# A change to a kernel

A Trainium2 kernel in Tile for eight cores. Each change is traced through the code before it is run; then its result is given, and at the end why.

## The reference

~~~python
import jax, jax.numpy as jnp
from jax import lax
import numpy as np
D_MODEL = 1024
BATCH = 1
SEQ = 512
DEPTH = 2
N_META = 16
EXPAND = 2
D_INNER = EXPAND * D_MODEL
N_A = DEPTH // 2
N_B = DEPTH - N_A
GLA_HEADS = 4
GLA_DK_TOTAL = D_INNER // 2
GLA_HEAD_K = GLA_DK_TOTAL // GLA_HEADS
GLA_HEAD_V = D_INNER // GLA_HEADS
GLA_GATE_RANK = 16
GLA_GATE_NORMALIZER = 16.0
GLA_CHUNK = 16
GLA_IN_COLS = 2 * GLA_DK_TOTAL + D_INNER + GLA_GATE_RANK + D_INNER
FOX_HEADS = 16
FOX_HEAD_DIM = D_INNER // FOX_HEADS
FOX_BLOCK = 128
FOX_IN_COLS = 2 * D_INNER
KV_COLS = 2 * D_INNER + FOX_HEADS
RMS_EPS = 1e-6
NEG_INF = -1e30
kernel_name = "gla_fox_yoco_meta_hybrid"
def rmsnorm(x, g):
    xf = x.astype(jnp.float32)
    y = xf * lax.rsqrt(jnp.mean(xf * xf, axis=-1, keepdims=True) + RMS_EPS)
    return (y * g.astype(jnp.float32)).astype(x.dtype)
def gla_chunked(q, k, v, log_a):
    B, L, H, dk = q.shape
    dv = v.shape[-1]
    n_chunks = L // GLA_CHUNK
    def to_chunks(t):
        return t.reshape(B, n_chunks, GLA_CHUNK, H, t.shape[-1]).transpose(1, 0, 3, 2, 4)
    qc, kc, vc, gc = to_chunks(q), to_chunks(k), to_chunks(v), to_chunks(log_a.astype(jnp.float32))
    causal = jnp.tril(jnp.ones((GLA_CHUNK, GLA_CHUNK), dtype=bool))
    def step(S, inp):
        qn, kn, vn, gn = inp
        b = jnp.cumsum(gn, axis=-2)
        b_last = b[..., -1:, :]
        q_dec = qn * jnp.exp(b)
        k_inv = kn * jnp.exp(-b)
        k_rem = kn * jnp.exp(b_last - b)
        attn = jnp.where(causal, jnp.einsum('bhik,bhjk->bhij', q_dec, k_inv), 0.0)
        o = jnp.einsum('bhij,bhjv->bhiv', attn, vn) + jnp.einsum('bhik,bhkv->bhiv', q_dec, S)
        S = jnp.exp(b_last[..., 0, :])[..., None] * S + jnp.einsum('bhjk,bhjv->bhkv', k_rem, vn)
        return S, o
    S0 = jnp.zeros((B, H, dk, dv), jnp.float32)
    _, o = lax.scan(step, S0, (qc, kc, vc, gc))
    return o.transpose(1, 0, 3, 2, 4).reshape(B, L, H, dv).astype(v.dtype)
def gla_layer(h, norm_g, w_in, w_gate_up, b_gate, head_norm_g, w_out):
    B, L, _ = h.shape
    proj = rmsnorm(h, norm_g) @ w_in
    o1 = GLA_DK_TOTAL
    o2 = 2 * GLA_DK_TOTAL
    o3 = o2 + D_INNER
    o4 = o3 + GLA_GATE_RANK
    q, k, v, g_low, r = jnp.split(proj, [o1, o2, o3, o4], axis=-1)
    log_a = jax.nn.log_sigmoid((g_low @ w_gate_up + b_gate).astype(jnp.float32)) / GLA_GATE_NORMALIZER
    q = q.reshape(B, L, GLA_HEADS, GLA_HEAD_K) * (GLA_HEAD_K ** -0.5)
    k = k.reshape(B, L, GLA_HEADS, GLA_HEAD_K)
    v = v.reshape(B, L, GLA_HEADS, GLA_HEAD_V)
    log_a = log_a.reshape(B, L, GLA_HEADS, GLA_HEAD_K)
    o = gla_chunked(q, k, v, log_a)
    o = rmsnorm(o, head_norm_g).reshape(B, L, D_INNER)
    return h + (o * jax.nn.silu(r)) @ w_out
def fox_shared_kv(h, kv_norm_g, w_kv, b_forget):
    B, L, _ = h.shape
    proj = rmsnorm(h, kv_norm_g) @ w_kv
    k, v, f_logit = jnp.split(proj, [D_INNER, 2 * D_INNER], axis=-1)
    k = k.reshape(B, L, FOX_HEADS, FOX_HEAD_DIM).transpose(0, 2, 1, 3)
    v = v.reshape(B, L, FOX_HEADS, FOX_HEAD_DIM).transpose(0, 2, 1, 3)
    log_f = jax.nn.log_sigmoid((f_logit + b_forget).astype(jnp.float32))
    cum = jnp.cumsum(log_f, axis=1).transpose(0, 2, 1)
    return k, v, cum
def fox_layer(h, norm_g, w_in, w_out, k, v, cum):
    B, L, _ = h.shape
    q, r = jnp.split(rmsnorm(h, norm_g) @ w_in, 2, axis=-1)
    q = q.reshape(B, L, FOX_HEADS, FOX_HEAD_DIM).transpose(0, 2, 1, 3) * (FOX_HEAD_DIM ** -0.5)
    bounds = [0, N_META] + list(range(N_META + FOX_BLOCK, L + 1, FOX_BLOCK))
    outs = []
    for start, end in zip(bounds[:-1], bounds[1:]):
        s = jnp.einsum('bhqd,bhkd->bhqk', q[:, :, start:end], k[:, :, :end]).astype(jnp.float32)
        s = s + cum[:, :, start:end, None] - cum[:, :, None, :end]
        causal = jnp.arange(start, end)[:, None] >= jnp.arange(end)[None, :]
        p = jax.nn.softmax(jnp.where(causal, s, NEG_INF), axis=-1)
        outs.append(jnp.einsum('bhqk,bhkd->bhqd', p.astype(v.dtype), v[:, :, :end]))
    o = jnp.concatenate(outs, axis=2).transpose(0, 2, 1, 3).reshape(B, L, D_INNER)
    return h + (o * jax.nn.silu(r)) @ w_out
def setup_float32(seed: int = 0) -> dict:
    key = jax.random.key(0)
    ks = jax.random.split(key, 16)
    f32 = jnp.float32
    nrm = lambda k, shape, scale: jax.random.normal(k, shape, f32) * scale
    return {
        "x": nrm(ks[0], (BATCH, SEQ, D_MODEL), 1.0),
        "meta_tokens": nrm(ks[1], (N_META, D_MODEL), 1.0),
        "norm_g": 1.0 + nrm(ks[2], (DEPTH, D_MODEL), 0.02),
        "gla_w_in": nrm(ks[3], (N_A, D_MODEL, GLA_IN_COLS), D_MODEL ** -0.5),
        "gla_w_gate_up": nrm(ks[4], (N_A, GLA_GATE_RANK, GLA_DK_TOTAL), GLA_GATE_RANK ** -0.5),
        "gla_b_gate": nrm(ks[5], (N_A, GLA_DK_TOTAL), 0.02),
        "gla_head_norm_g": 1.0 + nrm(ks[6], (N_A, GLA_HEAD_V), 0.02),
        "gla_w_out": nrm(ks[7], (N_A, D_INNER, D_MODEL), 0.5 * D_INNER ** -0.5),
        "kv_norm_g": 1.0 + nrm(ks[8], (D_MODEL,), 0.02),
        "fox_w_kv": nrm(ks[9], (D_MODEL, KV_COLS), D_MODEL ** -0.5),
        "fox_b_forget": nrm(ks[10], (FOX_HEADS,), 0.02),
        "fox_w_in": nrm(ks[11], (N_B, D_MODEL, FOX_IN_COLS), D_MODEL ** -0.5),
        "fox_w_out": nrm(ks[12], (N_B, D_INNER, D_MODEL), 0.5 * D_INNER ** -0.5),
        "final_norm_g": 1.0 + nrm(ks[13], (D_MODEL,), 0.02),
    }
def reference_float32(x, meta_tokens, norm_g, gla_w_in, gla_w_gate_up, gla_b_gate, gla_head_norm_g,
              gla_w_out, kv_norm_g, fox_w_kv, fox_b_forget, fox_w_in, fox_w_out, final_norm_g):
    B = x.shape[0]
    meta = jnp.broadcast_to(meta_tokens[None].astype(x.dtype), (B, N_META, D_MODEL))
    h = jnp.concatenate([meta, x], axis=1)
    k_sh = v_sh = cum_sh = None
    for layer in range(DEPTH):
        if layer < N_A:
            h = gla_layer(h, norm_g[layer], gla_w_in[layer], gla_w_gate_up[layer], gla_b_gate[layer],
                          gla_head_norm_g[layer], gla_w_out[layer])
        else:
            if layer == N_A:
                k_sh, v_sh, cum_sh = fox_shared_kv(h, kv_norm_g, fox_w_kv, fox_b_forget)
            j = layer - N_A
            h = fox_layer(h, norm_g[layer], fox_w_in[j], fox_w_out[j], k_sh, v_sh, cum_sh)
    h = rmsnorm(h, final_norm_g)
    return h[:, N_META:]
_drawn_inputs = setup_float32
def setup_float32(seed=0):
    import zlib
    import numpy as np
    out = dict(_drawn_inputs(seed))
    spreads = {}
    factors = {'norm_g': 4.274,
     'gla_b_gate': 8.0,
     'gla_head_norm_g': 8.0,
     'kv_norm_g': 8.0,
     'fox_b_forget': 8.0,
     'final_norm_g': 2.746}
    for name, (base, spread) in spreads.items():
        noise = np.random.default_rng([zlib.crc32(name.encode()), seed]).standard_normal(out[name].shape)
        drawn = base * np.exp(spread * noise) if base else spread * noise
        out[name] = __import__('jax').numpy.asarray(drawn.astype(out[name].dtype))
    for name, factor in factors.items():
        out[name] = (out[name] * factor).astype(out[name].dtype)
    return out
def setup_inputs():
    return {k: jnp.asarray(v).astype(jnp.bfloat16) for k, v in setup_float32(0).items()}
def reference(**inputs):
    out = reference_float32(**{k: v.astype(jnp.float32) for k, v in inputs.items()})
    return jax.tree.map(lambda v: v.astype(jnp.bfloat16), out)
~~~

## The kernel

This version passes the check below. Parts that the changes do not touch are left out, as marked.

~~~python
from contextlib import ExitStack
import numpy as np
import ml_dtypes
import concourse.bass as bass
import concourse.tile as tile
from concourse import mybir
ACT = mybir.ActivationFunctionType
ALU = mybir.AluOpType
BF = mybir.dt.bfloat16
F16 = mybir.dt.float16
F32 = mybir.dt.float32
U16 = mybir.dt.uint16
L = 528
HALF = 264
N = 88
M = 11
EPS = 1e-6
ALL8 = ("core_a", "core_b", "hbm")
HEAD4 = ("core_a", "core_b")
def input_shard_spec():
    return {
        "gla_w_gate_up": (None, None, HEAD4),
        "gla_b_gate": (None, HEAD4),
        "gla_w_out": (None, HEAD4, None),
        "fox_b_forget": (ALL8,),
        "fox_w_out": (None, ALL8, None),
    }
QI, QD, QL32, QL64 = 0, N, 2 * N, 2 * N + 32
KD, KL64, KL32 = 2 * N + 56, 3 * N + 56, 3 * N + 120
ETOT = 3 * N + 152
# ... lines 31 to 47 left out
def _pack(parts, dt):
    off, cols, o = {}, [], 0
    for k, v in parts.items():
        off[k] = (o, v.shape[1])
        o += v.shape[1]
        cols.append(v)
    return off, np.concatenate(cols, 1).astype(dt)
def _consts16():
    te, trem = _tables()
    a = np.arange(N)
    tri = (np.arange(128)[:, None] <= a[None, :]).astype(np.float64)
    return _pack({"te": te, "trem": trem, "id": np.eye(128), "tri": tri}, np.float16)
def _constsbf():
    neg = np.where(np.arange(N)[None, :] > np.arange(128)[:, None], 1e30, 0.0)
    return np.concatenate([np.eye(128), neg], 1).astype(ml_dtypes.bfloat16)
def _half_table():
    t = np.zeros((2, 128, N + 1))
    a = np.arange(N)
    t[1, a, a] = 1.0
    t[0, a[16:], a[16:]] = 1.0
    t[0, N + np.arange(16), np.arange(16)] = 1.0
    t[1, :, N] = 1.0
    return t.reshape(256, N + 1).astype(np.float16)
def _own_table():
    t = np.zeros((8, 128, 2 * M))
    m = np.arange(M)
    for c in range(8):
        t[c, c * M + m, m] = 1.0
        t[c, N + m, M + m] = 1.0
    return t.reshape(1024, 2 * M).astype(ml_dtypes.bfloat16)
def _sel_table():
    t = np.zeros((128, 2 * N))
    p = np.arange(N)
    t[8 + p % 8, p] = 1.0
    t[p[:, None], N + p[None, :]] = p[:, None] // 8 == p[None, :] // 8
    return t.astype(ml_dtypes.bfloat16)
class Plan:
    HOP = 0.17
    def __init__(self, arrivals, resources, fill):
        self.fill = fill
        self.window = 0.25
        self.lean = {"ACT": 0.0, "DVE": 0.0, "POOL": 0.0}
        self.free = {}
        self.time = dict(arrivals)
        self.res = {k: [0.0] * n for k, n in resources.items()}
        self.chains = []
    def add(self, gen, prio, after=0.0):
        self.chains.append([list(prio), gen, after, None, next(gen), (after, None)])
    def start(self, chain):
        engs, durs, deps, acq, rel, sig = chain[4]
        low = 0.0
        base, on = chain[5] if "^" in deps else chain[2:4]
        for d in deps:
            if d == "^":
                continue
            if d.lstrip("?") not in self.time:
                return None
            if d[0] == "?":
                continue
            low = max(low, self.time[d] + self.HOP)
        need = {}
        for a in acq:
            need[a] = need.get(a, 0) + 1
        for a, n in need.items():
            if len(self.res[a]) < n:
                return None
            low = max(low, sorted(self.res[a])[n - 1] + self.HOP)
        best = None
        for eng, dur in zip(engs, durs):
            t = base + (self.HOP if on not in (None, eng) else 0.03 if eng == "PE" else 0.12)
            t = max(t, self.free.get(eng, 0.0), low)
            cost = t + dur + (self.lean[eng] if len(engs) > 1 else 0.0)
            if best is None or cost < best[0]:
                best = (cost, t, eng, dur)
        return best[1:]
    def run(self):
        while self.chains:
            cand = [(self.start(c), i) for i, c in enumerate(self.chains)]
            cand = [(x, i) for x, i in cand if x is not None]
            assert cand, [c[4] for c in self.chains]
            first = min(x[0] for x, i in cand)
            (t, eng, dur), i = min(((x, i) for x, i in cand if x[0] <= first + self.window),
                                   key=lambda x: (self.chains[x[1]][0][0], x[0][0]))
            c = self.chains[i]
            engs, durs, deps, acq, rel, sig = c[4]
            if eng == "PE":
                self.fill(t - self.free.get(eng, 0.0))
            end = t + dur
            self.free[eng] = end
            for a in acq:
                self.res[a].sort()
                self.res[a].pop(0)
            for a in rel:
                a, _, lag = a.partition("@")
                self.res[a].append(end + float(lag or 0))
            for a in sig:
                a, _, lag = a.partition("@")
                self.time[a] = end + float(lag or 0)
            if "^" not in deps:
                c[5] = (c[2], c[3])
            if "^" not in deps or end >= c[2]:
                c[2], c[3] = end, eng
            if len(c[0]) > 1:
                c[0].pop(0)
            try:
                c[4] = c[1].send(eng)
            except StopIteration:
                self.chains.pop(i)
def step(eng, dur, deps="", acq="", rel="", sig=""):
    durs = dur if isinstance(dur, tuple) else (dur,)
    return eng.split("/"), durs, deps.split(), acq.split(), rel.split(), sig.split()
ORDER = []
AFTER = []
SLACK = (0.25, 0.0)
def pe(cols):
    return cols / 1950.0
def kernel(tc, ins, outs):
    nc = tc.nc
    out = outs[0]
    V, S, T, G = nc.vector, nc.scalar, nc.tensor, nc.gpsimd
# ... lines 168 to 174 left out
    with ExitStack() as ctx:
        P = ctx.enter_context(tc.sbuf_pool(name="persist", bufs=1))
        W = ctx.enter_context(tc.sbuf_pool(name="work", bufs=2))
        PS = ctx.enter_context(tc.psum_pool(name="ps", bufs=1))
        def bank(shape, dt=F32):
            return PS.tile(shape, dt, tag="mm", name="mm", bufs=7)
# ... lines 181 to 184 left out
        def q_sync(dst, src):
            nc.sync.dma_start(out=dst, in_=src)
        def wload(dst, src):
            nc.sync.dma_start(out=dst, in_=src.rearrange("(k p) c -> p k c", p=128))
        xt = [P.tile([N + 16, 1024], BF, name="x0"), P.tile([N, 1024], BF, name="x1"), P.tile([N, 1024], BF, name="x2")]
# ... lines 190 to 193 left out
        wk = P.tile([128, 8, 256], BF, name="wk", tag="wk")
        wq = P.tile([128, 8, 256], BF, name="wq", tag="wq")
        wv = P.tile([128, 8, 512], BF, name="wv", tag="wv")
        wr = P.tile([128, 8, 512], BF, name="wr", tag="wr")
        wg = P.tile([128, 8, 16], BF, name="wg")
        rows1 = P.tile([16, 128], BF, name="rows1")
        rows = P.tile([20, 128], BF, name="rows")
        kbf = P.tile([128, 128 + N], BF, name="kbf")
        hsel = P.tile([128, N + 1], F16, name="hsel")
        k16 = P.tile([128, c16.shape[1]], F16, name="k16")
        wup = P.tile([17, 256], BF, name="wup")
        S.dma_start(out=rows1[:], in_=ins["norm_g"][:, :].flatten().rearrange("(k p) -> k p", p=128))
        S.dma_start(out=wup[0:16, :], in_=ins["gla_w_gate_up"][0, :, :])
        S.dma_start(out=wg[:], in_=gw[0, :, 4096:4112].rearrange("(k p) c -> p k c", p=128))
        G.dma_start(out=kbf[:], in_=dbf[:, :])
        G.dma_start(out=wup[16:17, :], in_=ins["gla_b_gate"][:, :])
        q_sync(hsel[:], dhalf[bass.ds(half * 128, 128), :])
        q_sync(xt[1][:], xin[0, bass.ds(half * 264 + 72, N), :])
        wload(wk[:], gw[0, :, bass.ds(head * 256 + 1024, 256)])
        q_sync(xt[2][:], xin[0, bass.ds(half * 264 + 160, N), :])
        wload(wv[:, :, 0:256], gw[0, :, bass.ds(head * 512 + 2048, 256)])
        q_sync(k16[:], d16[:, :])
        wload(wv[:, :, 256:512], gw[0, :, bass.ds(head * 512 + 2304, 256)])
        G.dma_start(out=rows[0:8, :], in_=ins["kv_norm_g"][:].rearrange("(k p) -> k p", p=128))
        G.dma_start(out=rows[8:16, :], in_=ins["final_norm_g"][:].rearrange("(k p) -> k p", p=128))
        G.dma_start(out=rows[16:20, :], in_=ins["gla_head_norm_g"][:, :].flatten().rearrange("(k p) -> k p", p=128))
        wload(wq[:], gw[0, :, bass.ds(head * 256, 256)])
        wload(wr[:, 0:4], gw[0, 0:512, bass.ds(head * 512 + 4112, 512)])
        wload(wr[:, 4:8], gw[0, 512:1024, bass.ds(head * 512 + 4112, 512)])
        voff = cid * 256
        kvw, fw = ins["fox_w_kv"], ins["fox_w_in"]
        w2 = dict((nm, P.tile([128, 8, 256], BF, name="w2" + nm)) for nm in "kq")
        wload(w2["k"][:], kvw[:, bass.ds(voff, 256)])
        wload(w2["q"][:], fw[0, :, bass.ds(voff, 256)])
        w2["v"] = P.tile([128, 8, 258], BF, name="w2v")
        bf_row = P.tile([1, 2], BF, name="bf_row")
        q_sync(bf_row[:], ins["fox_b_forget"][:].rearrange("(o c) -> o c", o=1))
        wo1 = P.tile([128, 4, 1024], BF, name="wo1")
        nc.sync.dma_start(out=wo1[:], in_=ins["gla_w_out"][0, :, :].rearrange("(k p) c -> p k c", p=128))
        wload(w2["v"][:, :, 0:256], kvw[:, bass.ds(voff + 2048, 256)])
        with nc.allow_non_contiguous_dma(reason="two forget columns"):
            wload(w2["v"][:, :, 256:258], kvw[:, bass.ds(cid * 2 + 4096, 2)])
        xo = []
        osel = P.tile([128, 2 * M], BF, name="osel")
        ksel = P.tile([N, 2 * N], BF, name="ksel")
        wo2 = []
        def late_loads():
            yield step("SP", 2.4, "rs21", sig="xo@2.0 ksel@2.2")
            for j in range(2):
                xo.append(P.tile([N + M, 1024], BF, name="xo%d" % j, tag="xo%d" % j))
            xo.append(P.tile([N + M, 1024], BF, name="xo2"))
# ... lines 245 to 253 left out
            w = w2["r"] = P.tile([128, 8, 256], BF, name="w2r")
            wload(w[:], fw[0, :, bass.ds(voff + 2048, 256)])
            yield step("SP", 1.6, "rb00 rb01 rb10 rb11 rb20 rb21", sig="wo2@2.0")
            w = P.tile([128, 2, 1024], BF, name="wo2", tag="wo2")
            wo2.append(w)
            nc.sync.dma_start(out=w[:], in_=ins["fox_w_out"][0, :, :].rearrange("(k p) c -> p k c", p=128))
        def c16v(name, n=None, m=None):
            o, w = o16[name]
            return k16[0:(n or 128), o:o + (m or w)]
        id16 = c16v("id")
        idb = kbf[:, 0:128]
        negm = kbf[:, 128:128 + N]
        ones_bf = P.tile([128, 128], BF, name="ones_bf")
        V.memset(ones_bf[:], 1.0)
        warm = P.tile([128, 256], BF, name="warm")
        V.memset(warm[:], 1.0)
        ones_row = P.tile([1, 128], BF, name="ones_row")
        V.memset(ones_row[:], 1.0)
        epsc = P.tile([128, 1], F32, name="epsc")
        V.memset(epsc[:], EPS)
        epsy = P.tile([128, 1], F32, name="epsy")
        V.memset(epsy[:], EPS / 4096.0)
        wps = PS.tile([128, 512], F32, name="wps")
        def fill(gap):
            cols = int((gap - 0.1) * 1500)
            while cols >= 128:
                c = min(cols, 256)
                T.matmul(wps[:, 0:c], ones_bf[:], warm[:, 0:c], start=True, stop=True)
                cols -= c
        fill(1.3)
        gains = P.tile([128, 36], F32, name="gains")
# ... lines 285 to 287 left out
        ghead = P.tile([128, 4], F32, name="ghead")
        sflag = P.tile([128, 1], F32, name="sflag")
        V.tensor_copy(sflag[:], hsel[:, N:N + 1])
        ktl = []
        gtl = []
        for b in range(3):
            t = P.tile([128, 2, 5, N], BF, name="ktd%d" % b)
            G.memset(t[:], 0.0)
            ktl.append(t)
            t = P.tile([128, N], F16, name="gtx%d" % b)
            V.memset(t[:], 1.0)
            gtl.append(t)
        KT = P.tile([128, 2, L], F16, name="KT")
        QT = P.tile([128, 2, L], F16, name="QT")
        SR = P.tile([128, 2, L], F16, name="SR")
        xv = P.tile([128, 5, 8, N], F16, name="xv", tag="wv")
        XV = [xv[:, t] for t in range(5)] + [P.tile([128, 8, N], F16, name="xv5", tag="xw0")[:]]
        V2 = [P.tile([N, 256], F16, name="V2_%d" % t) for t in range(6)]
        FL = [P.tile([N, 2, 2], F16, name="FL%d" % t) for t in range(6)]
        CB = P.tile([128, 2, L], F32, name="CB", tag="wq")
        h1 = [P.tile([128, 2 * M, 8], F16, name="h1_%d" % j) for j in range(3)]
        rs1 = [P.tile([128, 8, 64], F16, name="rs1_%d" % i) for i in range(2)]
        rs2 = [P.tile([128, 8, 64], F16, name="rs2_%d" % i) for i in range(2)]
        ra = [P.tile([128, 8, 8 * M], F16, name="ra%d" % j) for j in range(3)]
        rb = [P.tile([128, 2, 8, 8, M], F16, name="rb%d" % j) for j in range(3)]
        rc = [P.tile([128, 8, 8 * M], F16, name="rc%d" % t) for t in range(6)]
        rd = [P.tile([N, 8, 128], BF, name="rd%d" % t) for t in range(6)]
        shared = [t[:] for t in rs1 + rs2 + ra + rb + rc + rd]
        cc = ctx.enter_context(
            tc.collective(replica_groups=[list(range(8))], shared_outs=shared, sems=25))
        def send(dst, src, sem, **kw):
            n = cc.remote_dma_broadcast_einops(dst, src, remote_sem=cc.sems[sem], **kw)
            cc.wait_inc(cc.sems[sem], n, acquire=[dst])
        def evac(eng, dst, src, scale=None):
            if eng == "ACT":
                if scale is None:
                    S.copy(dst, src)
                else:
                    S.activation(dst, src, ACT.Copy, scale=scale)
            elif scale is None:
                V.tensor_copy(dst, src)
            else:
                V.tensor_scalar_mul(dst, src, scale)
        def on(e):
            return G if e == "POOL" else V
        def rstd_from(dst, src, n, inv, eps=None):
            S.activation(dst, src, ACT.Ln, bias=epsc[0:n, :] if eps is None else eps, scale=inv)
            S.activation(dst, dst, ACT.Exp, bias=0.0, scale=-0.5)
        def silu(dst, rp, shape, width, sig, gain=None):
            yield step("DVE", 0.07 + width * 1.04e-3, acq="sil", rel="ps")
            rcl = W.tile([128] + shape, F16, name="sil_r")
# ... lines 339 to 341 left out
            e = W.tile([128] + shape, F32, name="sil_e")
# ... lines 343 to 346 left out
            sg = W.tile([128] + shape, F16, name="sil_s")
# ... lines 348 to 356 left out
        B = [dict() for _ in range(3)]
        def more_gains():
            yield step("PE", 0.12, "rows", acq="ps")
            gps2 = bank([128, 20], BF)
            T.transpose(gps2[:], rows[:], idb[0:20, 0:20])
            yield step("DVE", 0.18, rel="ps", sig="gains")
            V.tensor_copy(gains[:, 16:36], gps2[:])
            V.tensor_scalar_mul(ghead[:], gains[:, 32:36], 1.0 / 64.0)
        bfb = P.tile([N, 2], F32, name="bfb")
        def bias():
            yield step("PE", 0.1, "bfr", acq="ps")
            bp = bank([N, 2])
            T.matmul(bp[:], ones_row[:, 0:N], bf_row[:], start=True, stop=True)
            yield step("DVE", 0.07, rel="ps", sig="bfb")
            V.tensor_copy(bfb[:], bp[:])
        pick = [("hsel", hsel[0:N + 16, 0:N]), ("kbf", idb[0:N, 0:N])]
        def prep0(b):
# ... lines 374 to 382 left out
            xw = d["xw"] = P.tile([128, 8, N], F16, name="xw%d" % b, tag="xw%d" % b)
# ... lines 384 to 391 left out
        def norm0(b):
            d = B[b]
            n = N if b else N + 16
            junk = W.tile([n, 1024], BF, name="junk", tag="z")
            rs = P.tile([n, 1], F32, name="xrs%d" % b)
            rq = P.tile([n, 1], F32, name="xrq%d" % b)
# ... lines 398 to 405 left out
            dg = P.tile([n, N], F16, name="dg%d" % b)
# ... lines 407 to 411 left out
            rn = d["rn"] = P.tile([128, N], F16, name="rn%d" % b)
            evac(e, rn[:], bp[:])
            e = yield step("DVE/POOL", (0.46, 1.5), "xw%d" % b, sig="xn%d" % b)
            d["xn"] = P.tile([128, 8, N], F16, name="xn%d" % b)
            on(e).tensor_mul(d["xn"][:], d["xw"][:], rn[:].unsqueeze(1).broadcast_to([128, 8, N]))
        def prep(b):
            d = B[b]
            rows_n = N
            junk = W.tile([N + 16, 1024], BF, name="junk", tag="z")
            rs = P.tile([N, 1], F32, name="xrs%d" % b)
            rq = P.tile([N, 1], F32, name="xrq%d" % b)
# ... lines 423 to 430 left out
            dg = P.tile([N, N], F16, name="dg%d" % b)
            V.tensor_scalar_mul(dg[:], idb[0:N, 0:N], rs[:])
            xn = P.tile([128, 8, N], F16, name="xn%d" % b)
# ... lines 434 to 445 left out
        def gate(b):
# ... lines 447 to 463 left out
            ab = P.tile([N, 256], F32, name="ab%d" % b)
# ... lines 465 to 470 left out
            la = P.tile([N, 256], F16, name="la%d" % b)
            V.scalar_tensor_tensor(la[:], lg[:], 0.0, ab[:], op0=ALU.min, op1=ALU.subtract)
            d["la"] = la
        def kk(b):
# ... lines 475 to 482 left out
            ks = P.tile([128, 2, N], F16, name="ks%d" % b)
# ... lines 484 to 488 left out
        def vv(b):
# ... lines 490 to 498 left out
            vt = W.tile([128, 4, N], F16, name="vt", tag="u")
# ... lines 500 to 505 left out
            vs = P.tile([N, 512], F16, name="vs%d" % b)
            evac(e, vs[:], vq[:])
            d["vs"] = vs
        def rem(b):
# ... lines 510 to 522 left out
            ers = W.tile([N, 256], F32, name="ers")
            S.activation(ers[:], er[:], ACT.Exp)
            yield step("DVE", 0.34, rel="ps ers", sig="kr%d" % b)
            kr = P.tile([N, 256], F16, name="kr%d" % b)
# ... lines 527 to 529 left out
            dec = P.tile([128, 2], F32, name="dec%d" % b)
            S.activation(dec[:], dps[:], ACT.Exp)
            d["dec"] = dec
        def state(b):
# ... lines 534 to 540 left out
            st = P.tile([128, 2, 512], F16, name="st%d" % b)
# ... lines 542 to 550 left out
        def handoff(i):
            yield step("POOL", 0.1, "st2%d" % i, sig="rs1%d@0.85" % i)
            send(rs1[i][:], B[2]["st"][:, i, :].rearrange("p (r f) -> p r f", f=64), i, rearrange="R p S f -> S p R f")
            s2 = P.tile([128, 1024], F16, name="s2_%d" % i, tag="xo%d" % i)[:, 0:512].rearrange("p (h s f) -> p h s f", h=4, s=2)
            ev = rs1[i][:].rearrange("p (h s) f -> p h s f", s=2)[:, :, 0, :]
            for s in range(2):
                e = yield step("ACT/DVE", (0.32, 0.14), "rs1%d" % i + " ^" * s)
                evac(e, s2[:, :, s, :], ev)
            yield step("POOL", 0.1, sig="rs2%d@0.85" % i)
            send(rs2[i][:], s2.rearrange("p h s f -> p (h s) f"), 20 + i, rearrange="R p S f -> S p R f")
        def carry(b):
            yield step("DVE", 0.13, "dec%d" % (b - 1) + (" sc1" if b == 2 else ""), sig="sc%d" % b)
            sc = P.tile([128, 2], F32, name="sc%d" % b)
            if b == 1:
                V.tensor_scalar_mul(sc[:], B[0]["dec"][:], sflag[:])
            else:
                V.tensor_mul(sc[:], B[1]["sc"][:], B[1]["dec"][:])
            B[b]["sc"] = sc
        def qq(b):
            d = B[b]
            yield step("PE", pe(16 * N), "xn%d wq" % b, acq="ps")
            qp = bank([128, 2, N])
            for c in range(2):
                for k in range(8):
                    T.matmul(qp[:, c, :], wq[:, k, c * 128:(c + 1) * 128], d["xn"][:, k, :], start=k == 0, stop=k == 7)
            e = yield step("ACT/DVE", (0.2, 0.25), rel="ps", sig="q%d" % b)
            q = P.tile([128, 2, N], F16, name="qs%d" % b)
            evac(e, q[:], qp[:])
            d["q"] = q
        def ee(b):
            d = B[b]
            yield step("PE", pe(2 * ETOT), "la%d k16" % b, acq="ps ps")
            es = P.tile([128, 2, ETOT], F32, name="es%d" % b)
# ... lines 584 to 593 left out
        def lv(b):
            d = B[b]
            e = yield step("DVE/POOL", (0.6, 1.15), "q%d es%d ks%d" % (b, b, b), sig="lv%d" % b)
            q, ks, es, kt, E = d["q"], d["ks"], d["es"], ktl[b], on(e)
            d["ql32"] = P.tile([128, 2, 32], BF, name="ql32_%d" % b)
            d["ql64"] = P.tile([128, 2, 24], BF, name="ql64_%d" % b)
            E.tensor_mul(d["ql64"][:], q[:, :, 64:N], es[:, :, QL64:QL64 + 24])
            E.tensor_mul(d["ql32"][:], q[:, :, 32:64], es[:, :, QL32:QL32 + 32])
            E.tensor_mul(kt[:, :, 3, 0:64], ks[:, :, 0:64], es[:, :, KL64:KL64 + 64])
            E.tensor_mul(kt[:, :, 4, 0:32], ks[:, :, 0:32], es[:, :, KL32:KL32 + 32])
        def qix(b):
            d = B[b]
            e = yield step("DVE/POOL", (0.26, 0.45), "q%d es%d" % (b, b), sig="qi%d" % b)
            qi = P.tile([128, 2, N], F16, name="qi%d" % b)
            qx = P.tile([128, 2, N], F16, name="qx%d" % b)
            d["qi"], d["qx"] = qi, qx
            on(e).tensor_mul(qi[:], d["q"][:], d["es"][:, :, QI:QI + N])
            e = yield step("DVE/POOL", (0.26, 0.45), "sc%d" % b if b else "", sig="qx%d" % b)
            sc = d["sc"][:].unsqueeze(2).broadcast_to([128, 2, N]) if b else sflag[:].unsqueeze(1).broadcast_to([128, 2, N])
            on(e).tensor_mul(qx[:], qi[:], sc)
        def aa(b):
# ... lines 615 to 618 left out
            qd = P.tile([128, 2, N], BF, name="qd%d" % b)
# ... lines 620 to 625 left out
            for s, (a, z) in enumerate(ends):
# ... lines 627 to 632 left out
                for lt, rt in terms:
                    for i in range(2):
                        cnt += 1
                        T.matmul(ap[:, a:z], lt[:, i, :], rt[:, i, :], start=cnt == 1, stop=cnt == 2 * len(terms))
            yield step("DVE", 0.16, rel="ps", sig="at%d" % b)
            at = P.tile([N, N], F16, name="at%d" % b)
            V.tensor_mul(at[:], ap[:], c16v("tri", N))
            d["at"] = at
        def rr(b):
            d = B[b]
            yield step("PE", pe(16 * N), "xn%d wr0 wr1 ?gains" % b, acq="ps")
            rp = bank([128, 4, N])
            for c in range(4):
                if c == 2:
                    yield step("PE", pe(16 * N))
                for k in range(8):
                    T.matmul(rp[:, c, :], wr[:, k, c * 128:(c + 1) * 128], d["xn"][:, k, :], start=k == 0, stop=k == 7)
            sr = P.tile([128, 4, N], F16, name="sr%d" % b)
            d["sr"] = sr
            yield from silu(sr[:], rp[:], [4, N], 4 * N, "sr%d" % b, ghead[:].unsqueeze(2).broadcast_to([128, 4, N]))
        def orms(b):
            d = B[b]
            yield step("ACT", 0.36, "u%d" % b, rel="ps", sig="sq%d" % b)
            sq = W.tile([128, 4, N], BF, name="sq")
# ... lines 657 to 662 left out
            rs = d["rs"] = P.tile([128, N], F32, name="ors%d" % b)
# ... lines 664 to 666 left out
        def oy(b):
# ... lines 668 to 680 left out
            u = W.tile([128, 4, N], F16, name="u", tag="u")
            V.tensor_mul(u[:], op[:], d["sr"][:])
            yield step("PE", pe(16 * N), "wo1", acq="ps ya")
            ys = []
            def ymm(hf):
                y = bank([128, 4, N])
                for k in range(4):
                    for c in range(4):
                        kc = (hf * 4 + k) * 128
                        T.matmul(y[:, k, :], wo1[:, c, kc:kc + 128], u[:, c, :], start=c == 0, stop=c == 3)
                ys.append(y)
            ymm(0)
            yield step("PE", pe(16 * N), acq="ps")
            ymm(1)
            ya = W.tile([128, N, 8], F16, name="ya", tag="ya", bufs=3)
# ... lines 696 to 700 left out
        def tok_major(y):
            return y[:].rearrange("p k n -> p n k")
        XR = {}
        XB = []
        def resid(j):
            yield step("PE", 0.2, "xo", acq="ps")
            xp = bank([128, 2 * M, 8])
            for k in range(8):
                T.matmul(xp[:, :, k], xo[j][:, k * 128:(k + 1) * 128], osel[0:N + M, :], start=True, stop=True)
            e = yield step("ACT/DVE", (0.2, 0.25), rel="ps", sig="xr%d" % j)
            XR[j] = P.tile([128, 2 * M, 8], BF, name="xr%d" % j)
            evac(e, XR[j][:], xp[:])
        def rms_steps(h, m, out):
            yield step("ACT", 0.2, rel="")
            sq = W.tile([128, 2 * M, 8], BF, name="hsq", bufs=4)
            S.activation(sq[:, 0:m, :], h, ACT.Square)
            yield step("PE", 0.2, acq="ps")
            sp = bank([128, m])
            for k in range(8):
                T.matmul(sp[:], ones_bf[:], sq[:, 0:m, k], start=k == 0, stop=k == 7)
            yield step("ACT", 0.42, rel="ps")
            rstd_from(out, sp[:], 128, 1.0 / 1024.0)
        def owner1(j):
# ... lines 724 to 730 left out
            r = P.tile([128, m], F32, name="hr%d" % j)
            yield from rms_steps(hp[:], m, r[:])
            yield step("DVE", 0.25)
            if not XB:
                XB.append(P.tile([128, 2048], F16, name="xb", tag="wo2"))
# ... lines 736 to 745 left out
        def fold(nm, g0):
            c = 258 if nm == "v" else 256
            for k in range(8):
                yield step("POOL", 0.57, "gains w2" + nm, sig="f" + nm if k == 7 else "")
                w = w2[nm]
                t = w2s[nm] = w[:].bitcast(F16)
                G.tensor_mul(t[:, k, :], w[:, k, :], gains[:, g0 + k:g0 + k + 1].broadcast_to([128, c]))
        def both(t, j):
            return t.rearrange("p c (h n) -> p c h n", h=2)[:, :, :, j * N:(j + 1) * N]
# ... lines 755 to 771 left out
        def relay(t):
            e = yield step("DVE/POOL", (0.25, 0.9), "rb%d%d" % (t % 3, t // 3), sig="xv%d" % t)
            on(e).tensor_copy(XV[t].rearrange("p k (r t) -> p k r t", t=M), rb[t % 3][:, t // 3].rearrange("p r k t -> p k r t"))
        def vproj(t):
# ... lines 776 to 781 left out
            f = P.tile([N, 2], F32, name="f%d" % t)
            ab = P.tile([N, 2], F32, name="fa%d" % t)
# ... lines 784 to 796 left out
        def vevac(t):
            e = yield step("ACT/DVE", (0.28, 0.34), "vp%d f%d" % (t, t), rel="ps", sig="V%d" % t)
            evac(e, V2[t][:], VP[t][:, 0:256])
        VP = {}
# ... lines 801 to 815 left out
                    V.tensor_scalar_add(CB[:, h, t0:mk], cp[:, h, :], CB[:, h, t0 - 1:t0])
        PP = {}
        SM, DN, PT = {}, {}, {}
        U2W = 12 * N
        WR = P.tile([128, U2W + 4 * 6 * N], F16, name="wr2", tag="wr")
        U = {}
        def scores(t, h):
# ... lines 823 to 825 left out
            need = " ".join("K%d" % j for j in range(min(t, 2) + 1)) + " Q%d" % (t % 3)
            yield step("PE", pe(mk + N), need + " ?CB%d" % t, acq=" ".join(["ps"] * len(segs)) + " p")
            sps = []
            for a, e in segs:
# ... lines 830 to 834 left out
                sps.append(sp)
            yield step("DVE", 0.08 + 0.19 * (len(segs) - 1) + mk * 1.04e-3, "CB%d" % t, acq="z", rel=" ".join(["ps"] * len(segs)))
            z = W.tile([N, L], F32, name="z", tag="z")
            mx = W.tile([N, 2], F32, name="mx", bufs=4)
            last = len(segs) - 1
            for i, (a, e) in enumerate(segs):
                V.tensor_tensor_reduce(out=z[:, a:e], in0=sps[i][:], in1=CB[0:N, h, a:e], op0=ALU.add, op1=ALU.min, scale=1.0,
                                       scalar=mx[:, 0:1] if i else 3e38, accum_out=mx[:, i:i + 1])
            yield step("ACT", 0.3 + mk * 0.83e-3, rel="z", sig="e%d%d" % (t, h))
            p = W.tile([N, L], F16, name="p", bufs=4)
            if t not in SM:
                SM[t] = W.tile([N, 2], F32, name="sm")
            S.activation(p[:, 0:mk], z[:, 0:mk], ACT.Exp, bias=mx[:, last:last + 1], scale=-1.0, accum_out=SM[t][:, h:h + 1])
            PP[t, h] = p
        def norm(t):
            yield step("DVE", 0.07, "e%d0 e%d1" % (t, t))
            V.reciprocal(SM[t][:], SM[t][:])
            e = yield step("DVE/POOL", (0.26, 0.45), sig="n%d" % t)
            DN[t] = W.tile([N, 2, N], F16, name="dn")
            on(e).tensor_mul(DN[t][:], id16[0:N, 0:N].unsqueeze(1).broadcast_to([N, 2, N]), SM[t][:].unsqueeze(2).broadcast_to([N, 2, N]))
        def tr(t, h):
            mk = t * N + N
            nb = 1 + (t == 5)
            yield step("PE", pe(mk), "n%d" % t, acq="ps pts" + " ps" * (nb - 1), rel="p@0.2")
            p, dn = PP[t, h], DN[t]
            pts = PT[t, h] = WR[:, U2W + len(PT) % 4 * 6 * N:][0:N, 0:6 * N].rearrange("p (j n) -> p j n", n=N)
            groups = [list(range(t + 1))] if nb == 1 else [[0, 1, 2], [3, 4, 5]]
            pt = []
            for js in groups:
                b = bank([N, len(js), N])
                pt.append(b)
                for i, j in enumerate(js):
                    T.matmul(b[:, i, :], p[:, j * N:(j + 1) * N], dn[:, h, :], start=True, stop=True)
            for js, b in zip(groups, pt):
                n = len(js) * N
                e = yield step("ACT/DVE", (0.06 + n * 0.83e-3, 0.07 + n * 1.04e-3), "^" if js[0] else "", rel="ps", sig="pt%d%d" % (t, h) if js[-1] == t else "")
                evac(e, pts[:, js[0]:js[-1] + 1, :], b[:])
        def pv(t):
            t0 = t * N
            mk = t0 + N
            yield step("PE", pe(2 * mk), "pt%d0 pt%d1 " % (t, t) + " ".join("V%d" % i for i in range(t + 1)) + " ?SR%d" % (t % 3), acq="ps", rel="pts pts")
            op = bank([128, 2, N])
            for h in range(2):
                for j in range(t + 1):
                    T.matmul(op[:, h, :], V2[j][:, h * 128:(h + 1) * 128], PT[t, h][:, j, :], start=j == 0, stop=j == t)
            yield step("DVE", 0.26, "SR%d" % (t % 3), rel="ps", sig="uu%d" % t)
            U[t] = WR[:, t * 2 * N:(t + 1) * 2 * N].rearrange("p (h n) -> p h n", h=2)
            V.tensor_mul(U[t], op[:], SR[:, :, t0:mk])
        def y2(t):
            yield step("PE", pe(8 * N), "uu%d wo2" % t, acq="ps ya")
            yb = W.tile([128, N, 8], F16, name="yb", tag="ya", bufs=3)
# ... lines 886 to 901 left out
        GT, SUM = [], []
        def tail_consts():
            yield step("PE", 0.07, "ksel rows", acq="ps")
            g = bank([N, 128])
            T.matmul(g[:], ksel[0:20, 0:N], rows[:], start=True, stop=True)
            e = yield step("ACT/DVE", (0.17, 0.2), rel="ps")
            GT.append(P.tile([N, 128], F32, name="gt"))
            evac(e, GT[0][:], g[:])
            e = yield step("DVE/POOL", (0.15, 0.3), sig="gT")
            SUM.append(P.tile([N, N], F32, name="sum"))
            on(e).tensor_copy(SUM[0][:], ksel[0:N, N:2 * N])
        def owner2(t):
# ... lines 914 to 918 left out
                T.matmul(hp[:], rc[t][:, i, :], id16, start=False, stop=i == 7)
            yield step("ACT", 0.26)
            sq = W.tile([N, 128], BF, name="sq2")
            ss = W.tile([N, 1], F32, name="ss2", bufs=3)
            S.activation(sq[:], hp[:], ACT.Square, scale=1.0 / 32.0, accum_out=ss[:])
            yield step("PE", 0.08, "gT", acq="ps")
            sp = bank([N, 1])
            T.matmul(sp[:], SUM[0][:], ss[:], start=True, stop=True)
            yield step("ACT", 0.4, rel="ps")
            r = W.tile([N, 1], F32, name="r2", bufs=3)
            rstd_from(r[:], sp[:], N, 1.0)
            yield step("DVE", 0.27, rel="ps")
            xf = P.tile([N, 128], BF, name="xf%d" % t)
# ... lines 932 to 935 left out
        def final(t):
            yield step("SP", 1.0, "rd%d" % t)
            if t == 0:
                nc.sync.dma_start(out=out[0, 6:72, :].flatten().rearrange("(r q d) -> q r d", r=6, d=128), in_=rd[0][:, 2:8, :])
                nc.sync.dma_start(out=out[0, 0:6, :].flatten().rearrange("(q d) -> q d", d=128), in_=rd[0][40:N, 1, :])
            else:
                nc.sync.dma_start(out=out[0, t * N - 16:t * N + N - 16, :].flatten().rearrange("(r q d) -> q r d", r=8, d=128), in_=rd[t][:])
        plan = Plan(
            dict(x0=3.75, kbf=3.9, hsel=4.3, wg=4.2, x1=5.15, x2=7.65, wk=7.1, wup=7.1, wv0=9.25, k16=9.8, wv1=11.4, rows=5.5,
                 wq=13.0, wr0=14.6, wr1=16.2, w2k=17.75, w2q=19.35, bfr=19.6, wo1=22.75, w2v=24.7),
            dict(ps=7, ers=2, sil=2, ya=3, z=2, p=4, pts=4),
            fill)
        chains = []
# ... lines 949 to 971 left out
        for i, c in enumerate(chains):
            plan.add(c, ORDER[i] if ORDER else [i], AFTER[i] if AFTER else 0.0)
        plan.window, plan.lean["ACT"] = SLACK
        plan.free["PE"] = 3.5
        with tc.manual_schedule():
            plan.run()
        print("PLAN", {k: round(v, 1) for k, v in plan.time.items()})
~~~

## The check

Each version is built for the chip and then run in the instruction-level simulator with its race detector on. The run must end, and the outputs must be finite and agree with the reference within bounds. A version can fail by a data race, a semaphore race, a deadlock, NaN or inf, wrong values, a read of memory that it has not written, or a refusal by the build. The simulator fills memory that was never written with NaN and refuses most reads of bytes that still belong to an earlier tile. Tile gives a tile its slot at its first write; tiles of one tag take their slots in the order in which the code first writes them, while other ready work may be reordered; a deadlock over slots is found when the kernel is built.

## Change 1, to the kernel above

~~~diff
--- before.py
+++ after.py
@@ -156,9 +156,170 @@
 def step(eng, dur, deps="", acq="", rel="", sig=""):
     durs = dur if isinstance(dur, tuple) else (dur,)
     return eng.split("/"), durs, deps.split(), acq.split(), rel.split(), sig.split()
-ORDER = []
-AFTER = []
-SLACK = (0.25, 0.0)
+ORDER = [
+    [164.5, -13.79, -271.37],
+    [573.3, 285.66, 365.84, 461.68, 565.24, 648.35, 863.86],
+    [-390.47, -347.44, -266.25, -277.35, -440.84, -592.85, -923.93],
+    [-75.24, -586.38],
+    [394.49, -168.3, -109.3, -156.83, -193.16],
+    [112.37, 122.97, -84.1, 128.92],
+    [532.7, 531.0, 1021.74],
+    [561.51, 395.76, -381.81],
+    [134.73, -70.86, -169.04, -222.23, -427.05, -338.68, -476.68],
+    [173.65, -196.55, -360.22, -177.07, -153.75, -569.49, -688.49],
+    [-1287.37, -1326.86],
+    [-40.84, 53.74, 399.15, 243.17, 710.31],
+    [-473.63, -229.94, -527.95, -578.21],
+    [333.02, 332.7, 815.3],
+    [-439.25, -319.61, -490.44, -504.42, -382.08, -64.35, -95.3],
+    [-519.32, -471.23, -772.51, -670.31, -653.5, -970.14, -938.34],
+    [-294.92, -186.22],
+    [237.57, 543.31, 674.76, 463.29, 639.93],
+    [854.54, 202.23, 357.37, 726.75],
+    [-115.77, -58.4, -121.67],
+    [195.37, 301.49, -383.62, -20.05],
+    [537.3, 30.9, -250.34, -80.36],
+    [-367.92, -807.78],
+    [1220.28],
+    [123.71],
+    [48.28, -121.25, -192.61, 166.17, 494.51, 221.22, 502.51],
+    [-182.85, -28.46, -13.32, 448.41],
+    [220.39, 232.57],
+    [268.94, 35.37, 240.07, 232.06, 350.84, 134.02, 470.36, 367.16],
+    [-185.92, -896.58],
+    [85.46, 522.46, 398.39],
+    [-696.37],
+    [-160.73, -156.4, -145.19],
+    [423.65, 40.73],
+    [-604.88, -692.43, -951.75, -976.61, -874.55, -993.03, -865.28, -804.52],
+    [-781.44, -539.38, -761.71, -713.52, -303.58, -507.95, -251.59],
+    [-32.67, -55.55, 284.5, -355.81],
+    [663.49, 534.35],
+    [391.09, 181.23, 50.15, 159.01, 366.28, 220.79, 213.31, 157.92],
+    [326.8, 801.45],
+    [388.79, 785.74, 744.43],
+    [-1201.08],
+    [-329.25, 5.07, -85.11],
+    [728.36, 1183.18],
+    [336.92, 243.48, 401.62, 689.97, 364.35, 370.04, 301.56, 411.56],
+    [558.59, 438.66, 434.31, 495.21, 791.26, 808.21, 439.9],
+    [219.66, 250.54, 319.88, 573.38],
+    [696.86, 333.79],
+    [850.22, 927.68, 925.74, 943.89, 696.08, 760.7, 764.26, 663.89],
+    [1201.39, 374.29],
+    [-205.8, -75.64, 399.85],
+    [772.24],
+    [620.85, 525.07, 351.38],
+    [583.7, 681.76],
+    [709.19, 618.21, 652.06, 617.81, 625.15, 702.52, 758.23, 660.93],
+    [-70.83, -246.22, 124.28],
+    [97.93, 164.5],
+    [261.57, 234.04, 575.66, 289.48, 154.44, 174.98, 418.91, 317.85],
+    [539.59, 335.36, 76.67, 408.08, 540.64, 482.19, 248.99, 322.44],
+    [618.19, 449.7, 409.35, 476.57, 292.41, 569.71, 762.02, 778.8],
+    [124.27, 243.88, 388.97, 340.45, 345.08, 667.82, 661.89, 461.54],
+    [-39.7, -441.18, -275.47],
+    [-159.51, 10.2, -335.28],
+    [92.11, -554.63, -27.59],
+    [-213.57],
+    [-581.91, -803.64, -746.69, -759.2, -993.32, -824.88, -827.66, -565.71],
+    [-184.94],
+    [-188.47, -333.35],
+    [-37.88, -288.52, -264.58],
+    [167.16, 52.3, -235.37],
+    [37.32, -107.73, 221.59],
+    [190.29, 195.13, -252.39],
+    [-45.77],
+    [1035.08, 772.86, 959.96, 1137.67, 992.95, 732.38, 916.73, 527.76],
+    [358.99],
+    [309.54, -667.54],
+    [80.17, 83.82, 243.93],
+    [-306.71, 48.21, 370.67],
+    [-558.14, -585.51, -481.27, -365.2, -614.24, -400.59, -589.36],
+    [144.85, 60.81],
+    [-12.71, -90.58],
+    [466.91, -69.61],
+    [-374.47, -1217.74],
+    [-752.11, -496.01, -522.05, -1055.47, -904.6, -1299.66],
+    [791.84, 1194.43, 885.59],
+    [-608.36, -728.1, -1066.97],
+    [1211.01],
+    [118.58, 79.98, 138.15, 252.54, -219.45, -43.29, -260.12, -360.06],
+    [-58.99],
+    [-156.66, 55.44],
+    [-434.68, -697.02, -538.6],
+    [-155.81, -25.58, 86.52],
+    [356.0, 451.84, 699.26, 456.32, 93.03, 157.96, 343.41],
+    [242.78, -4.46],
+    [-209.1, -249.48],
+    [44.05, 422.9],
+    [-479.79, -369.07],
+    [-180.01, 270.02, 362.19, 203.15, 148.01, 96.07],
+    [-246.47, -261.99, -398.75, -399.29, -321.61, -253.84, -624.95],
+    [628.93],
+    [318.37],
+    [18.87, 46.23, 272.57, 282.53, 487.61, 638.27, 566.91, 384.98],
+    [1084.71],
+    [120.06, -155.69],
+    [462.68, 356.82, 834.0],
+    [-127.28, -8.02, -425.73],
+    [36.07, 53.85, 122.74, 346.95, 553.22, 211.89, 436.91],
+    [206.0, 315.56],
+    [1007.67, 772.36],
+    [398.41, 42.62],
+    [481.19, 1411.19],
+    [-207.67, 88.33, 274.28, 435.42, 91.68, 191.61],
+    [19.28, -38.19, -176.18, 91.15, 332.58, 390.29, 42.63],
+    [-490.15],
+    [214.13],
+    [297.83, 12.48, 261.38, -298.32, -44.84, -97.61, -348.79, -536.9],
+    [81.27],
+    [100.5, 415.84],
+    [-216.02, -379.11, -500.2],
+    [-260.03, 206.38, 329.19],
+    [-938.07, -411.48],
+    [63.31, 864.07],
+    [-76.9, -776.63],
+    [65.45, 61.81],
+    [145.9, 183.97, 140.32, -46.44, 2.68, -114.14],
+    [46.85, -301.98, 3.66, -268.62, -393.81, -682.75, -684.23],
+    [170.9],
+    [-496.21],
+    [99.87, -144.21, -240.04, -163.07, -176.4, -173.94, 10.73, -256.05],
+    [939.69],
+    [-250.36, -686.33],
+    [423.28, 46.48, 146.88],
+    [271.76, 115.69, 413.35],
+    [-275.63, -248.97],
+    [104.37, 525.91],
+    [95.9, -30.29],
+    [505.4, -654.24],
+    [-1051.58, -1136.7, -1267.09, -1301.4, -1457.53, -1271.92],
+    [565.18, 776.15, 480.83, 679.15, 500.34, 632.32, 1068.17],
+    [314.77],
+    [40.52, 49.21],
+    [-10.35, 219.76, -11.77],
+    [-198.92, -277.28, -565.85],
+    [-334.98, 486.61],
+    [-290.37, -217.71, -369.18, -396.09, -189.86, -295.63],
+    [530.14, 410.31, 377.63, 401.49, 275.02, 61.07, 369.79],
+    [306.97],
+    [-322.41, -64.95, -46.97, 10.99, -123.25, -192.8, -224.91],
+    [26.06],
+]
+AFTER = [
+    0.00, 0.00, 0.00, 8.41, 0.00, 14.19, 19.84, 0.00, 0.00, 0.00, 0.00, 8.49, 0.00, 0.00, 11.34,
+    0.00, 0.00, 15.98, 0.00, 0.00, 0.00, 0.00, 0.00, 0.00, 0.00, 0.00, 0.00, 31.95, 0.00, 0.00,
+    13.48, 0.00, 0.00, 0.00, 21.53, 28.20, 30.86, 0.00, 0.00, 16.94, 0.00, 17.85, 24.36, 0.00,
+    23.12, 0.00, 0.00, 37.96, 0.00, 24.31, 26.39, 0.00, 0.00, 0.00, 22.54, 0.00, 38.84, 0.00, 0.00,
+    0.00, 47.22, 0.00, 0.00, 42.95, 0.00, 44.84, 46.06, 0.00, 52.86, 51.12, 0.00, 59.66, 0.00, 0.00,
+    0.00, 0.00, 0.00, 0.00, 58.05, 0.00, 0.00, 0.00, 0.00, 0.00, 0.00, 43.82, 48.06, 0.00, 0.00,
+    51.21, 0.00, 52.43, 0.00, 0.00, 0.00, 0.00, 0.00, 0.00, 0.00, 73.59, 47.43, 50.31, 0.00, 0.00,
+    58.19, 56.00, 0.00, 0.00, 0.00, 0.00, 0.00, 0.00, 0.00, 0.00, 55.32, 0.00, 60.36, 0.00, 0.00,
+    0.00, 0.00, 0.00, 0.00, 0.00, 61.27, 0.00, 71.91, 0.00, 0.00, 0.00, 0.00, 0.00, 0.00, 0.00,
+    67.88, 0.00, 69.95, 0.00, 0.00, 76.23, 0.00, 70.17, 0.00, 0.00, 0.00, 0.00, 0.00, 0.00, 0.00,
+]
+SLACK = (0.02, -0.1)
 def pe(cols):
     return cols / 1950.0
 def kernel(tc, ins, outs):
@@ -843,14 +1004,14 @@
             yield step("ACT", 0.3 + mk * 0.83e-3, rel="z", sig="e%d%d" % (t, h))
             p = W.tile([N, L], F16, name="p", bufs=4)
             if t not in SM:
-                SM[t] = W.tile([N, 2], F32, name="sm")
+                SM[t] = W.tile([N, 2], F32, name="sm", bufs=6)
             S.activation(p[:, 0:mk], z[:, 0:mk], ACT.Exp, bias=mx[:, last:last + 1], scale=-1.0, accum_out=SM[t][:, h:h + 1])
             PP[t, h] = p
         def norm(t):
             yield step("DVE", 0.07, "e%d0 e%d1" % (t, t))
             V.reciprocal(SM[t][:], SM[t][:])
             e = yield step("DVE/POOL", (0.26, 0.45), sig="n%d" % t)
-            DN[t] = W.tile([N, 2, N], F16, name="dn")
+            DN[t] = W.tile([N, 2, N], F16, name="dn", bufs=6)
             on(e).tensor_mul(DN[t][:], id16[0:N, 0:N].unsqueeze(1).broadcast_to([N, 2, N]), SM[t][:].unsqueeze(2).broadcast_to([N, 2, N]))
         def tr(t, h):
             mk = t * N + N
@@ -919,13 +1080,13 @@
                 T.matmul(hp[:], rc[t][:, i, :], id16, start=False, stop=i == 7)
             yield step("ACT", 0.26)
             sq = W.tile([N, 128], BF, name="sq2")
-            ss = W.tile([N, 1], F32, name="ss2", bufs=3)
+            ss = W.tile([N, 1], F32, name="ss2", bufs=6)
             S.activation(sq[:], hp[:], ACT.Square, scale=1.0 / 32.0, accum_out=ss[:])
             yield step("PE", 0.08, "gT", acq="ps")
             sp = bank([N, 1])
             T.matmul(sp[:], SUM[0][:], ss[:], start=True, stop=True)
             yield step("ACT", 0.4, rel="ps")
-            r = W.tile([N, 1], F32, name="r2", bufs=3)
+            r = W.tile([N, 1], F32, name="r2", bufs=6)
             rstd_from(r[:], sp[:], N, 1.0)
             yield step("DVE", 0.27, rel="ps")
             xf = P.tile([N, 128], BF, name="xf%d" % t)
@@ -941,8 +1102,8 @@
             else:
                 nc.sync.dma_start(out=out[0, t * N - 16:t * N + N - 16, :].flatten().rearrange("(r q d) -> q r d", r=8, d=128), in_=rd[t][:])
         plan = Plan(
-            dict(x0=3.75, kbf=3.9, hsel=4.3, wg=4.2, x1=5.15, x2=7.65, wk=7.1, wup=7.1, wv0=9.25, k16=9.8, wv1=11.4, rows=5.5,
-                 wq=13.0, wr0=14.6, wr1=16.2, w2k=17.75, w2q=19.35, bfr=19.6, wo1=22.75, w2v=24.7),
+            dict(x0=4.2, kbf=3.9, hsel=4.35, wg=4.15, x1=5.15, x2=7.45, wk=6.9, wup=5.2, wv0=9.0, k16=9.6, wv1=11.2, rows=6.9,
+                 wq=12.8, wr0=14.4, wr1=16.0, w2k=17.6, w2q=19.2, bfr=19.4, wo1=22.5, w2v=24.5),
             dict(ps=7, ers=2, sil=2, ya=3, z=2, p=4, pts=4),
             fill)
         chains = []
@@ -975,4 +1136,3 @@
         plan.free["PE"] = 3.5
         with tc.manual_schedule():
             plan.run()
-        print("PLAN", {k: round(v, 1) for k, v in plan.time.items()})
~~~

### Trace

1. The diff by hunk.
 - Hunk 1 fills `ORDER` and `AFTER` and sets `SLACK = (0.02, -0.1)`. It touches the order in which `Plan.run` resumes the generators, the ACT/DVE/POOL choice and the count of `fill` matmuls.
 - Hunk 2 sets `bufs=6` for tags `sm` and `dn` (were 2).
 - Hunk 3 sets `bufs=6` for `ss2` and `r2` (were 3).
 - Hunk 4 changes the arrival estimates given to `Plan`.
 - Hunk 5 removes a `print`.

2. Table lengths. The first hunk grows from 9 to 170 lines with 6 of context, so 164 lines are added. `ORDER = [`, `]`, `AFTER = [`, `]` and `SLACK` take 5, leaving 159 for rows. `AFTER` has 10 rows: nine of 15 and one (starting 13.48) of 14, which is 149 values. `ORDER` then has 159 - 10 = 149 rows. The two agree. The `chains` list is in an omitted part, so whether it has 149 entries cannot be read. A longer list would raise an IndexError at `ORDER[i]`; two tables of one odd length suggest one generated per chain.

3. Use of a row. `if len(c[0]) > 1: c[0].pop(0)` keeps the last priority for ever, so a short row cannot run empty. `min` uses the key (priority, start) over distinct indexed tuples, so negative floats are legal. `ORDER[i]` is copied by `list(prio)`, so the table is not mutated. The rows have plausible lengths: 8 for `fold`, 4 for `handoff`, 1 for `carry`, 3 for `scores`.

4. `AFTER` and `lean`. `add` stores `after` as the base time, a lower bound on that chain's first start. `AFTER` delays planned time only; it emits no instruction. `lean["ACT"] = -0.1` makes ACT cheaper in two-engine steps. Each `ACT/DVE` step printed passes the returned engine to `evac`; each `DVE/POOL` step passes it to `on(e)`. Is POOL ever given PSUM? Printed `DVE/POOL` steps (`lv`, `qix`, `relay`, `norm`, `tail_consts`, the `xn` multiply) have SBUF operands only. That closes.

5. Are data dependencies still kept under any priority? `start` returns None unless each named dependency is in `self.time`, including `?` ones. `norm` needs `e%d0 e%d1`; `tr` needs `n%d`; `pv` needs `pt%d0 pt%d1`, the V2 tiles up to t and `?SR`; the owner reads `gT`; `carry(2)` needs `sc1 dec1`. Producers are therefore emitted before consumers, and Tile adds the semaphores from the emitted order. Priority cannot break a named edge.

6. Arrivals. If real DMA is later than `x0=4.2` or `wup=5.2`, does a reader run early? No. The figures only steer ordering; readers wait on the DMA because Tile tracks the tile. `rows=6.9` is likewise an estimate, and every former key is still present: x0, kbf, hsel, wg, x1, x2, wk, wup, wv0, k16, wv1, rows, wq, wr0, wr1, w2k, w2q, bfr, wo1, w2v.

7. `sm`, `dn`. `SM[t]` is written at the first exp of t and read in `norm`; no resource counts it. With 2 slots, a free order could open three t values, and a third writer could wait behind an unissued reader. With 6 slots and six t values (V2 and rc have 6 tiles) no slot is ever reused, so no order can block here. `dn` is the same: one per t.

8. `ss2`, `r2`. One each per `owner2(t)`, six calls, six slots: no reuse. `sq2` stays at 2, but its only printed access is the ACT square that writes it as a discarded result, so its release needs nothing from another engine.

9. Space. Growth per partition: `dn` 4 x 352 = 1408 bytes; `sm`, `ss2`, `r2` some few hundred bytes even when padded to 32 each. About 1.7 KiB. The full total is not formed here, and growth is small.

10. Counted tags. `z` (2) in `scores`, `p` (4), `ya` (3), `sil` (2) and `ps` (7) are held by `acq`, independent of priority. `mx` has 4 buffers; it is allocated in the step that acquires `z` and last read in the step that releases it, so at most 2 are live. `hsq` has 4; `rms_steps` is called from `owner1(j)`, three j values by `ra`/`rb`. That holds.

11. Uncounted tag `u` with 2 slots: `vt` in `vv(b)` and `u` in `oy(b)`. Could the third `vt` be evacuated ahead of the first one's PE reads? The printed row sequence 3,7,7,2,5,4 repeats for three blocks, so the five-entry rows look like `vv`: [394, -168, -109, -157, -193], [-41, 54, 399, 243, 710], [238, 543, 675, 463, 640]. By that reading block 0's transpose at -157 and block 1's at 243 precede block 2's third step at 675 in preference. A wait by the evacuator on an earlier-issued PE read makes no cycle. The mapping is inferred, not printed.

12. `WR` ring: `len(PT) % 4 * 6 * N` with `pts=4`, released two at a time by `pv`. Call n takes the slot of call n-4. The resource counts slots without naming them. If a later `pv` runs before an earlier one, a free count of 2 could let call n overwrite a slot whose `pv` is still to be emitted, giving finite wrong values with no race, since Tile orders by emission. Is that forced by the numbers? The rows that fit t=2 show `tr` priorities 1007 and 398 with `pv` at 481; those that fit t=3 show 63 and -77, with `pv` at 65. So t=3 could overtake t=2 if both wait on PE at once.

13. Testing that. `first + self.window` with window 0.02 lets priority act only among steps starting within 0.02 of the earliest. A ready `tr(2,h)` loses only while a better PE step starts at the same instant. Scores carry DVE work of 0.08 + mk x 1.04e-3 per head up to t=4, for example 0.54 at mk=440, against (440+88)/1950 = 0.27 on PE, so scores load DVE more than PE, and t=2, ready earlier, normally goes first. For order t0,t1,t2,t3: calls 4,5 take slots 0,1 after `pv(0)`; calls 6,7 take 2,3 after `pv(1)`; last calls 10,11 take 2,3 after `pv(3)`. In order this is exact. No printed line forces overtaking.

14. Shared tags. `CB` over `wq`, `xv` over `wv`, `wr2` over `wr`, `xb` then `wo2`: each later tile is written after block 0's data has passed through the earlier one (`wo2` waits for `rb00`..`rb21`). `s2_1` and `xo1` are separated by `rs21`. Dependencies hold `xv`, `wo2` and `xo1`; for the rest the planned order counts too.

15. PSUM and PE fill. `fill` writes only `wps`, its own bank, 7 + 1 = 8 banks in all. The Trainium skill's PSUM page gives 8 banks and the rule that two engines may not use one bank at once; the fill count changes with the plan but only TensorE touches `wps`. Accumulation groups keep their loops, and `rr`, whose bank can be left and resumed at c==2, has no other group in that bank.

16. Weighing. No certain fault is found. The riskiest access is the `pts` write through `len(PT) % 4`; it is held by in-order `pv` releases, made likely by the 0.02 window but not proved. Second is a slot deadlock on `u` or `mm`. The widened `sm`, `dn`, `ss2`, `r2` can no longer block under free ordering. The forecast is a pass.

Verdict before the run: it passes the check (chance of passing: 72 in 100).

### Result

The version gave wrong values.

~~~text
AssertionError: relative error 1.922434e-01 > 2e-2
assert 0.19224343221494425 < 0.02
~~~

## Trying a fix

Step 12 found it: `len(PT) % 4` can overwrite a slot whose `pv` is still unemitted, likely giving the 1.922434e-01 against 2e-2. The new `ORDER` rows set it off. Slots need names: `pv` must return the exact slots it read. No other printed ring is indexed this way.

~~~diff
--- before.py
+++ after.py
@@ -978,4 +978,5 @@
         PP = {}
         SM, DN, PT = {}, {}, {}
+        SL, FREE = {}, [0, 1, 2, 3]
         U2W = 12 * N
         WR = P.tile([128, U2W + 4 * 6 * N], F16, name="wr2", tag="wr")
@@ -1019,5 +1020,6 @@
             yield step("PE", pe(mk), "n%d" % t, acq="ps pts" + " ps" * (nb - 1), rel="p@0.2")
             p, dn = PP[t, h], DN[t]
-            pts = PT[t, h] = WR[:, U2W + len(PT) % 4 * 6 * N:][0:N, 0:6 * N].rearrange("p (j n) -> p j n", n=N)
+            SL[t, h] = FREE.pop(0)
+            pts = PT[t, h] = WR[:, U2W + SL[t, h] * 6 * N:][0:N, 0:6 * N].rearrange("p (j n) -> p j n", n=N)
             groups = [list(range(t + 1))] if nb == 1 else [[0, 1, 2], [3, 4, 5]]
             pt = []
@@ -1039,4 +1041,5 @@
                 for j in range(t + 1):
                     T.matmul(op[:, h, :], V2[j][:, h * 128:(h + 1) * 128], PT[t, h][:, j, :], start=j == 0, stop=j == t)
+            FREE.extend((SL[t, 0], SL[t, 1]))
             yield step("DVE", 0.26, "SR%d" % (t % 3), rel="ps", sig="uu%d" % t)
             U[t] = WR[:, t * 2 * N:(t + 1) * 2 * N].rearrange("p (h n) -> p h n", h=2)
~~~

Each `tr` takes a slot whose reader has been emitted, whatever order the blocks take. The list holds as many entries as the `pts` count, since both change in the same resumed step, so `pop` never meets an empty list. The plan and the space stay as they were. The new waits point only at reads already emitted. The risk left is a second order fault in a left-out chain. Chance of passing: 83 in 100.

The patched version passed the check.

The run confirms that naming slots at release cures the wrong values. The patched version was not run on a chip. The patch gives up no part of the change and no overlap that the plan admits. It does not show which blocks crossed. "The new `ORDER` rows set it off" is narrower than the evidence: `AFTER`, `SLACK` and the arrival figures also steer emission, and no run separates them.

## Why change 1 failed

A count of free slots does not say which are free; `len(PT) % 4` is right only if the slot that call n - 4 took has been released when call n is made. A free count ensures that when slots are released in the order in which the `tr` calls took them, and not otherwise. The rule comes from the code. A chip would be harmed too, because the overwrite is in the emitted program. Before the change `ORDER` was empty and `[i]` was each chain's fixed priority; that this kept the blocks in order is likely, not printed.

The trace in hindsight. Step 12 found the line and even the symptom, "giving finite wrong values with no race". Step 13 dismissed it with "No printed line forces overtaking" and "t=2, ready earlier, normally goes first". No dependency in `pv` or `tr` orders one t against another: `pv` names only `pt%d0 pt%d1`, the V tiles and `?SR`. The 0.02 window only limits priority to steps that start almost together; it does not keep the blocks in order. Two blocks that both wait for `pts` can become startable at the same instant, and then priority decides.

`AFTER` sets a floor, between 8.41 and 76.23 where it is not zero, on the planned start of single chains, so a chain for a smaller t can start after one for a larger t. Step 4 passed over this with "`AFTER` delays planned time only": planned time decides the order of emission, and with it the call number in `len(PT)`. The reordering that the change exists to make was the thing to hold against `len(PT) % 4`.

Step 10 holds for what it lists: `z`, `p`, `ya`, `sil` and `ps` count pool tiles, whose slots Tile itself keeps. `pts` is counted in the same way, but it stands for `WR` slices chosen by hand, so the argument of step 10 does not carry over to it. Step 16 took the widened tags as evidence of safety, though the hand-made ring was left as it was. Its "held by in-order `pv` releases" is also false: nothing printed forces that order, and `pv` calls in order of t would not be enough. If the `tr` calls of two blocks alternate, the earlier block's `pv` frees the first and third slots taken, and the second call after it is given the second, which is still in use.

To carry over. When a change reorders generators under a counting resource, check every buffer whose slot is computed from a call count: a free count does not say which slot is free, so the index must come from the release, or the slots must be forced to be released in the order in which they were taken, or the buffer must have a slot for every call.
